# A change to a kernel

A Trainium2 kernel in Tile. Each change is traced through the code before it is run; then its result is given, and at the end why.

## The inputs

From the reference program:

~~~python
D_MODEL = 1024
BATCH = 1
SEQ = 1024
DEPTH = 1
CHUNK = 64
Q_BLOCK = 128
HEAD_DIM = 64
N_HEADS_FOX = 8
N_HEADS_DSA = 8
IDX_HEADS = 8
IDX_DIM = 64
TOPK_MAX = 256
ROPE_THETA = 10000.0
N_GROUPS = 4
EXPERTS_PER_GROUP = 8
N_EXPERTS = N_GROUPS * EXPERTS_PER_GROUP
TOP_K_INNER = 2
D_EXPERT = 512
EPS = 1e-6
W_FOX = N_HEADS_FOX * HEAD_DIM
W_DSA = N_HEADS_DSA * HEAD_DIM
IN_SPLITS = (W_FOX, W_FOX, W_FOX, N_HEADS_FOX,
             W_DSA, HEAD_DIM, HEAD_DIM,
             IDX_HEADS * IDX_DIM, IDX_DIM, IDX_HEADS,
             D_MODEL, D_MODEL)
IN_COLS = 3 * W_FOX + N_HEADS_FOX + W_DSA + 2 * HEAD_DIM + IDX_HEADS * IDX_DIM + IDX_DIM + IDX_HEADS + 2 * D_MODEL
kernel_name = 'streaming_hybrid_fox_dsa_hmoe_block'
~~~

The reference program's inputs, by name, type and shape:

~~~text
x: float32 [1, 1024, 1024]
c: float32 [1, 1024]
positions: int32 [1, 1024]
ada_w: float32 [1, 1024, 6144]
ada_b: float32 [1, 6144]
norm1_g: float32 [1, 1024]
norm2_g: float32 [1, 1024]
w_in: float32 [1, 1024, 4816]
b_fgt: float32 [1, 8]
b_gate: float32 [1, 2048]
qn_fox: float32 [1, 64]
kn_fox: float32 [1, 64]
qn_dsa: float32 [1, 64]
kn_dsa: float32 [1, 64]
w_proj_fox: float32 [1, 512, 1024]
w_proj_dsa: float32 [1, 512, 1024]
w_out: float32 [1, 1024, 1024]
router_w_grp: float32 [1, 1024, 4]
router_b_grp: float32 [1, 4]
router_w_exp: float32 [1, 1024, 32]
router_b_exp: float32 [1, 32]
exp_w1: float32 [1, 32, 1024, 512]
exp_w3: float32 [1, 32, 1024, 512]
exp_w2: float32 [1, 32, 512, 1024]
~~~

## The kernel

This version passes the check below. Parts that the changes do not touch are left out, as marked.

~~~python
import math
from contextlib import ExitStack
import concourse.bass as bass
import concourse.tile as tile
from concourse import mybir
from concourse._compat import with_exitstack
import concourse._compat as _compat
def _quiet(msg, *args, **kwargs):
    pass
_compat.warn_once_per_call_stack = _quiet
_compat.log.warn_once_per_call_stack = _quiet
bass.log.warn_once_per_call_stack = _quiet
F32 = mybir.dt.float32
F32R = mybir.dt.float32r
BF = mybir.dt.bfloat16
F16 = mybir.dt.float16
I32 = mybir.dt.int32
U32 = mybir.dt.uint32
AF = mybir.ActivationFunctionType
OP = mybir.AluOpType
AX = mybir.AxisListType
PSUM = bass.MemoryType.PSUM
P = 128
T = 1024
D = 1024
NT = T // P
KD = D // P
HD = 64
H = 8
CH = 64
NE = 32
NG = 4
DE = 512
EPS = 1e-6
NEG = -1.0e30
LOW = -3.0e38
C_FQ, C_FK, C_FV, C_FL = 0, 512, 1024, 1536
# ... lines 38 to 43 stand in the diff
_TWO_PI = (6.28125, 0.0019340515136718750, 1.2556659146e-06)
@with_exitstack
def kernel_body(ctx, tc, x, c, positions, ada_w, ada_b, norm1_g, norm2_g, w_in, b_fgt, b_gate,
                      qn_fox, kn_fox, qn_dsa, kn_dsa, w_proj_fox, w_proj_dsa, w_out,
                      rw_grp, rb_grp, rw_exp, rb_exp, w1, w3, w2, out, dbg=None):
    nc = tc.nc
    V, A, G, PE = nc.vector, nc.scalar, nc.gpsimd, nc.tensor
    SY = nc.sync
    dbg = dbg or {}
# ... lines 53 to 62 left out
    class Feed:
# ... lines 64 to 68 left out
        def put(self, gen, delay=0):
            self.queue.append([self.u + delay, gen])
        def one(self, force=False):
            for it in sorted(self.queue, key=lambda it: it[0]) if force else self.queue:
                if it not in self.active and (force or it[0] <= self.u):
                    self.active.append(it)
# ... lines 75 to 88 left out
        def unit(self, ns):
# ... lines 90 to 94 left out
            while self.search and self.budget > 0:
                g = self.search.pop(0)
                ns = next(g, None)
                if ns is not None:
                    self.budget -= ns
                    self.search.append(g)
# ... lines 101 to 105 left out
        def drain_search(self):
            while self.search:
                g = self.search.pop(0)
                if next(g, None) is not None:
                    self.search.append(g)
    feed = Feed()
    def bc(ap, shape):
        return ap.to_broadcast(shape)
    def hi_lo(hi, lo, src, ea=A, eb=V):
        if ea is A:
            A.activation(hi, src, AF.Copy)
        else:
            ea.tensor_copy(hi, src)
        eb.tensor_tensor(lo, src, hi.bitcast(F32), op=OP.subtract)
    def mm3(ps, lh, ll, rh, rl, first, last):
        PE.matmul(ps, lh, rh, start=first, stop=False)
        PE.matmul(ps, lh, rl, start=False, stop=False)
        PE.matmul(ps, ll, rh, start=False, stop=last)
    def rsqrt(dst, src, tmp, scale, bias):
        V.tensor_scalar(tmp[0], src, scale, bias, op0=OP.mult, op1=OP.add)
        A.activation(tmp[1], tmp[0], AF.Ln)
        A.activation(dst, tmp[1], AF.Exp, scale=-0.5)
        V.scalar_tensor_tensor(tmp[1], dst, -0.5, tmp[0], op0=OP.mult, op1=OP.mult)
        V.tensor_tensor(tmp[1], tmp[1], dst, op=OP.mult)
        V.scalar_tensor_tensor(dst, tmp[1], 1.5, dst, op0=OP.add, op1=OP.mult)
    def col(ap, n):
        return ap.rearrange("o (j p) -> p (o j)", p=P)
    cp = ctx.enter_context(tc.tile_pool(name="consts", bufs=1))
    jp = cp.tile([P, P], I32, name="jp")
    G.iota(jp, pattern=[[1, P]], base=0, channel_multiplier=-1)
    ident = cp.tile([P, P], F32, name="ident")
    V.tensor_scalar(ident, jp, 0.0, None, op0=OP.is_equal)
    identb = cp.tile([P, P], BF, name="identb")
    V.tensor_copy(identb, ident)
    ones = cp.tile([P, P], F32, name="ones")
    V.memset(ones, 1.0)
    causal = cp.tile([P, P], BF, name="causal")
    V.tensor_scalar(causal, jp, 0.0, NEG, op0=OP.is_gt, op1=OP.mult)
    bgc = cp.tile([P, 16], F32, name="bgc")
    rfq = cp.tile([P, NT, H], F32, name="rfq")
    rdq = cp.tile([P, NT, H], F32, name="rdq")
    dr = ctx.enter_context(tc.tile_pool(name="dr", bufs=1, space=bass.MemoryType.DRAM))
    fq_d = dr.tile([T, 512], F32, name="fq_d")
    dq_d = dr.tile([T, 512], F32, name="dq_d")
    fsum_d = dr.tile([H, T], F32, name="fsum_d")
    h2_d = dr.tile([T, D], F32, name="h2_d")
    gate_d = dr.tile([2 * D, T], F32, name="gate_d")
    mf_d = dr.tile([D, T], F32, name="mf_d")
    mp = ctx.enter_context(tc.tile_pool(name="modp", bufs=1))
    cz = mp.tile([P, KD, 32], F32, name="cz")
    G.memset(cz, 0.0)
# ... lines 157 to 162 left out
    dkh = kvp.tile([P, T], F32R, name="dkh")
    dkl = kvp.tile([P, T], F32R, name="dkl")
# ... lines 165 to 167 left out
    hh = hp.tile([P, KD, T], F32R, name="hh")
    hl = hp.tile([P, KD, T], F32R, name="hl")
    sP = ExitStack()
    sA = ExitStack()
    sa = sA.enter_context(tc.tile_pool(name="sa", bufs=2))
    pt0 = sP.enter_context(tc.tile_pool(name="pt0", bufs=4, space=PSUM))
# ... lines 174 to 177 left out
    def load_x(i):
        if i < NT:
            xts[i] = sa.tile([P, D], F32, name="xt", bufs=NT)
            SY.dma_start(xts[i], x[i * P:(i + 1) * P, :])
    def load_ada(n):
        c0 = n % 2 * D + n // 2 * 256
        src = ada_w[:, c0:c0 + 256].rearrange("(k p) f -> p k f", p=P)
        if 3 <= n < 7:
            adas[n] = []
            for f in (slice(0, 4), slice(4, 8)):
                w = sa.tile([P, D], F32, name="xt", bufs=NT).rearrange("p (k f) -> p k f", k=4)
# ... lines 189 to 199 left out
    posi = sa.tile([P, NT], I32, name="posi", bufs=1)
# ... lines 201 to 203 left out
    SY.dma_start(bcol.rearrange("p a k -> p (a k)"), col(ada_b[:, 0:2 * D], 16))
# ... lines 205 to 213 left out
    def row_load(ap, n, name):
        t = cp.tile([P, n], F32, name=name)
        SY.dma_start(t, bass.AP(tensor=ap.tensor, offset=ap.offset, ap=[[0, P], [1, n]]))
        return t
    csig = sa.tile([P, KD], F32, name="csig", bufs=1)
    A.activation(csig, craw, AF.Exp, scale=-1.0)
    V.tensor_scalar(csig, csig, 1.0, None, op0=OP.add)
    V.reciprocal(csig, csig)
    V.tensor_tensor(cz[:, :, 0], craw, csig, op=OP.mult)
    def ada_cols(w, n, bias, dst, pool1, name1, pool2, name2, work):
        ps = pool1.tile([P, 512], F32, name=name1)
        for k in range(KD):
            q = k % 4
            PE.matmul(ps[q * 32:(q + 1) * 32, :n], cz[:, k, :], w[:, k, :], start=k < 4, stop=k >= 4)
        rows = work.tile([P, 512], F32, name="rows")
        A.activation(rows[:, :n], ps[:, :n], AF.Copy)
        yield
        ps2 = pool2.tile([P, 512], F32, name=name2)
        PE.matmul(ps2[:, :n], ones, rows[:, :n], start=True, stop=False)
        PE.matmul(ps2[:, :n], ones[0:1, :], bias, start=False, stop=True)
        A.activation(dst, ps2[:, :n], AF.Copy)
    xT = aq.tile([P, KD, T], F32, name="xT", bufs=1)
    def norm_x(i):
        xs_ = [xts.pop(i), xts.pop(i + 1)]
        st = sa.tile([P, 4, 2], F32, name="stA")
        for j, xt in enumerate(xs_):
            jx = sa.tile([P, D], BF, name="jx", bufs=1)
            A.activation(jx, xt, AF.Square, accum_out=st[:, 0, j:j + 1])
        yield
        rsqrt(st[:, 1], st[:, 0], (st[:, 2], st[:, 3]), 1.0 / D, EPS)
        V.tensor_scalar(xs_[0], xs_[0], st[:, 1, 0:1], None, op0=OP.mult)
        G.tensor_tensor(xs_[1], xs_[1], bc(st[:, 1, 1:2], [P, D]), op=OP.mult)
        yield
        tps = []
        for j, xt in enumerate(xs_):
            for g in range(2):
                tp = pt0.tile([P, 4, P], F32, name="tp0")
                for q in range(4):
                    k = g * 4 + q
                    PE.transpose(tp[:, q, :], xt[:, k * P:(k + 1) * P], ident)
                tps.append(tp)
        load_ada(3 + i // 2)
        for j in range(2):
            t = slice((i + j) * P, (i + j + 1) * P)
# ... lines 258 to 275 left out
    def rope_tables():
        inv = sa.tile([P, 32], F32, name="inv", bufs=1)
        for j in range(32):
            G.memset(inv[:, j:j + 1], float(_INV_FREQ[j]))
# ... lines 280 to 282 left out
        V.tensor_tensor(ang, bc(posf[:, :, None], [P, NT, 32]), bc(inv[:, None, :], [P, NT, 32]), op=OP.mult)
        nf = sa.tile([P, NT, 32], F32, name="nf", bufs=1)
        ni = sa.tile([P, NT, 32], I32, name="ni", bufs=1)
        V.tensor_scalar(nf, ang, 1.0 / (2 * math.pi), None, op0=OP.mult)
# ... lines 287 to 292 left out
        V.tensor_scalar(ang, ang, math.pi / 2, None, op0=OP.add)
        V.tensor_scalar(sin, ang, math.pi, -2 * math.pi, op0=OP.is_gt, op1=OP.mult)
        V.tensor_tensor(ang, ang, sin, op=OP.add)
# ... lines 296 to 303 left out
    def products(k):
        for i in range(NT):
            t = slice(i * P, (i + 1) * P)
            mm3(ps0[i // 2][:, i % 2, :208], hh[:, k, t], hl[:, k, t], w0h[:, k], w0l[:, k],
                k == 0 and i % 2 == 0, k == KD - 1 and i % 2 == 1)
    def shift_scale(m):
        rows = []
        for n in (2 * m, 2 * m + 1):
            w = adas.pop(n)
            pa = pt0.tile([P, 4, P], F32, name="tp0")
# ... lines 314 to 318 left out
            rows.append(sa.tile([P, 2, P], F32, name="rows"))
# ... lines 320 to 337 left out
    rows = shift_scale(0)
# ... lines 339 to 341 left out
    rows = shift_scale(1)
# ... lines 343 to 345 left out
    rows = shift_scale(2)
# ... lines 347 to 349 left out
    rows = shift_scale(3)
# ... lines 351 to 355 left out
    V.tensor_tensor(knf, knf, qnf, op=OP.mult)
# ... lines 357 to 417 left out
    ptb = pB.enter_context(tc.tile_pool(name="ptB", bufs=2, space=PSUM))
    psx = pB.enter_context(tc.tile_pool(name="psB", bufs=3, space=PSUM))
    def tokens(c0, post, tiles=range(NT)):
        tiles = list(tiles)
# ... lines 422 to 436 left out
        bufs = 1 if name == "t1" else 2
        feed.take(name, bufs)
        return wk.tile([P, H, HD], F32, name=name, bufs=bufs)
    def rope(dst, src, n, i=None, eng=G):
# ... lines 441 to 451 left out
        V.tensor_tensor(d4, s4, c4, op=OP.mult)
# ... lines 453 to 456 left out
    def dup_keys(src, dh, dl, lag):
        sps = []
        for g in range(6):
# ... lines 460 to 469 left out
            if g > 0 and g < 5:
                sp = sps[g - 1]
                tp = ptb.tile([P, 2, 2, P], F32, name="tpB")
# ... lines 473 to 488 left out
    def misc_rest():
# ... lines 490 to 503 left out
        yield from rope(kr, kw, NT, eng=V)
# ... lines 505 to 513 left out
        V.tensor_tensor(ft, fl, ft, op=OP.min)
        A.activation(ft, ft, AF.Exp)
        A.activation(ft, ft, AF.Ln, bias=1.0)
        V.scalar_tensor_tensor(fl, fl, 0.0, ft, op0=OP.min, op1=OP.subtract)
# ... lines 518 to 520 left out
        for g in range(2):
            tp = ptb.tile([P, 4, P], F32, name="tpB")
# ... lines 523 to 531 left out
    xs = sX.enter_context(tc.tile_pool(name="xs", bufs=1, side="right"))
# ... lines 533 to 536 left out
    def turned_heads(src, stack, dst):
# ... lines 538 to 543 left out
        for g in range(2):
            tp = ptb.tile([P, 4, P], F32, name="tpB")
# ... lines 546 to 593 left out
    def select(tiles):
# ... lines 595 to 597 left out
        cnt = xs.tile([P, m], F32, name="cnt_", bufs=2)
# ... lines 599 to 631 left out
    def spread(gen):
        def post(i, ps):
            g = gen(i, ps)
            feed.put(g, next(g) or 0)
        return post
# ... lines 637 to 644 left out
        V.tensor_reduce(dst, sq, axis=AX.X, op=OP.add)
# ... lines 646 to 678 left out
    def gate_chunk(j, after=None):
# ... lines 680 to 765 left out
    def last_gates(q):
# ... lines 767 to 773 left out
        if q == 2:
            feed.drain()
            box.append(fox_turn(units[0], ptb.tile([P, 2, 2, P], F32, name="tpB"),
# ... lines 777 to 787 left out
        live = [[0.0, n, g, max(1.0, float(tot))] for n, (g, tot) in enumerate(streams)]
# ... lines 789 to 851 left out
    wf = fw.enter_context(tc.tile_pool(name="wkF", bufs=2, side="right"))
    psS = fw.enter_context(tc.tile_pool(name="psF", bufs=2, space=PSUM))
    psT = fw.enter_context(tc.tile_pool(name="ptF", bufs=3, space=PSUM))
# ... lines 855 to 889 left out
    def fox_values(u):
# ... lines 891 to 895 left out
        def values():
            j0, nj, pt_, done = ready.pop(0)
            clock.until(lambda: done)
            for j in range(nj):
                for e in range(2):
                    h = 2 * p + e
                    PE.matmul(pv[e * HD:(e + 1) * HD, :], vf[:, j0 + j, h * HD:(h + 1) * HD], pt_[:, j, e],
                              start=j0 + j == 0, stop=j0 + j == b)
            return 268 * nj
        for j0 in range(0, b + 1, 2):
            nj = min(2, b + 1 - j0)
            tp = psT.tile([P, 2, 2, P], F32, name="tpf")
            for j in range(nj):
                for e in range(2):
                    PE.transpose(tp[:, j, e, :], z[e][:, (j0 + j) * P:(j0 + j + 1) * P], ident)
            pt_ = wf.tile([P, 2, 2, P], F32, name="PTf", bufs=4)
            done = []
            evac(pt_[:, :nj], tp[:, :nj], done)
            ready.append((j0, nj, pt_, done))
# ... lines 915 to 919 left out
        t = slice(b * P, (b + 1) * P)
        hi_lo(ofh[:, p, t], ofl[:, p, t], pv, A, V)
    def proj_weights(w, dc, pool, split):
        cs = slice(dc * P, (dc + 1) * P)
# ... lines 924 to 931 left out
        hi_lo(h, l, r, A, G)
# ... lines 933 to 935 left out
    for s_ in range(len(units) + LAG):
        streams = []
        if s_ < len(units):
# ... lines 939 to 941 left out
            streams.append((fox_scores(u, units[s_ + 1] if s_ + 1 < len(units) else None), (u[1] + 1) * 218 + 540))
        if s_ == len(units) - 2:
            pw = {dc: proj_weights(w_proj_fox, dc, pwp, False) for dc in range(2)}
        if s_ >= LAG:
            u = units[s_ - LAG]
            streams.append((fox_values(u), (u[1] + 1) * 482))
# ... lines 948 to 951 left out
    def gate_load(wf, n, dc, t2):
        gt = wf.tile([P, 512], F32, name="gt", bufs=3)
        SY.dma_start(gt, gate_d[n * D + dc * P:n * D + (dc + 1) * P, t2 * 512:(t2 + 1) * 512])
# ... lines 955 to 957 left out
    psT = sD.enter_context(tc.tile_pool(name="ptS", bufs=2, space=PSUM))
    psV = sD.enter_context(tc.tile_pool(name="pvS", bufs=1, space=PSUM))
    psA = sD.enter_context(tc.tile_pool(name="paS", bufs=1, space=PSUM))
    def dsa_q(b):
        q = dl.tile([P, H, HD], F32, name="qd")
        SY.dma_start(q, dq_d[b * P:(b + 1) * P, :])
        V.tensor_tensor(q, q, bc(rdq[:, b, :, None], [P, H, HD]), op=OP.mult)
        st = dl.tile([P, H, 2, HD], F32, name="std")
        hi_lo(st[:, :, 0].bitcast(F32R), st[:, :, 1].bitcast(F32R), q, A, G)
        return st
    def dsa_turn(st):
        qT = dl.tile([P, H, P], F32R, name="qTd")
        for g in range(2):
            tp = psT.tile([P, 4, P], F32, name="tpd")
            for j in range(4):
                PE.transpose(tp[:, j, :], st[:, g * 4 + j], ident)
            A.activation(qT[:, g * 4:g * 4 + 4], tp, AF.Copy)
        return qT
    fw = ExitStack()
    wf = fw.enter_context(tc.tile_pool(name="wkP", bufs=2, side="right"))
    psM = fw.enter_context(tc.tile_pool(name="psP", bufs=4, space=PSUM))
    qs, turned = {}, {}
    for dc in range(KD):
        h, l = pw.pop(dc)
        gts = [gate_load(wf, 0, dc, t2) for t2 in range(2)]
        for t2 in range(2):
            t = slice(t2 * 512, (t2 + 1) * 512)
# ... lines 985 to 987 left out
            pr = wf.tile([P, 512], F32, name="pr")
            V.tensor_tensor(pr, ps, gts[t2], op=OP.mult)
            A.dma_start(mf_d[dc * P:(dc + 1) * P, t], pr)
# ... lines 991 to 994 left out
        if dc == 6:
            turned[0] = dsa_turn(qs.pop(0))
    fw.close()
    oSt.close()
    gmp = ctx.enter_context(tc.tile_pool(name="gmp", bufs=1, side="right"))
    gm = gmp.tile([P, 4 * D], F32, name="gm")
    oSt = ExitStack()
    odp = oSt.enter_context(tc.tile_pool(name="odT", bufs=1, side="right"))
    odh = odp.tile([P, 4, T], F32R, name="odh")
    odl = odp.tile([P, 4, T], F32R, name="odl")
    pwp = oSt.enter_context(tc.tile_pool(name="pwD", bufs=2, side="right"))
    fw = ExitStack()
    wf = fw.enter_context(tc.tile_pool(name="wkS", bufs=2, side="right"))
    psS = fw.enter_context(tc.tile_pool(name="psS", bufs=2, space=PSUM))
    def ada_rest(js):
        for j in js:
            w = wf.tile([P, KD, 256], F32, name="adw")
            c0 = 2 * D + j * 256
# ... lines 1013 to 1016 left out
            for _ in ada_cols(w, 256, br, gm[:, j * 256:(j + 1) * 256], psA, "pa", psA, "pa", wf):
                yield 1
            yield 1
    def dsa_scores(b):
# ... lines 1021 to 1023 left out
        qT = turned.pop(b)
        zs[b] = []
        for h in range(H):
            ps = psS.tile([P, T], F32, name="psd")
            for c0 in range(0, n, 512):
                w = min(512, n - c0)
                PE.matmul(ps[:, c0:c0 + w], qT[:, h], dkh[:, c0:c0 + w], start=True, stop=False)
                PE.matmul(ps[:, c0:c0 + w], qT[:, h], dkl[:, c0:c0 + w], start=False, stop=True)
# ... lines 1032 to 1034 left out
            if h == 5 and b + 1 < NT:
                turned[b + 1] = dsa_turn(qs.pop(b + 1))
                yield 860
    def dsa_values(b):
        z = zs.pop(b)
# ... lines 1040 to 1042 left out
        def values():
            j, pts, done = ready.pop(0)
            clock.until(lambda: len(done) == 2)
            for g in range(2):
                PE.matmul(pv[g * HD:(g + 1) * HD, :], dvt[:, j], pts[g], start=j == 0, stop=j == b)
            return 908
        for j in range(b + 1):
            pts, done = [], []
            for g in range(2):
                tp = psT.tile([P, 4, P], F32, name="tpd")
                for e in range(4):
                    PE.transpose(tp[:, e, :], z[g * 4 + e][:, j * P:(j + 1) * P], ident)
                pt_ = wf.tile([P, 4, P], F32, name="PTd", bufs=4)
                evac(pt_, tp, done)
                pts.append(pt_)
                yield 428
            ready.append((j, pts, done))
# ... lines 1060 to 1063 left out
        t = slice(b * P, (b + 1) * P)
        hi_lo(odh[:, :, t], odl[:, :, t], pv.rearrange("p (e t) -> p e t", e=4), A, V)
    for s_ in range(NT + 1):
        streams = []
        if s_ < NT:
            g = dsa_scores(s_)
            streams.append((g, (s_ + 1) * 109 * (H - 2) + 860))
            for _ in range(2 * (1 if s_ < 4 else 2)):
                clock.tick(next(g))
        if s_ > 0:
            streams.append((dsa_values(s_ - 1), s_ * 1764))
            streams.append((ada_rest((2 * s_ - 2, 2 * s_ - 1)), 6))
# ... lines 1076 to 1079 left out
    dump("gm", gm)
# ... lines 1081 to 1083 left out
    bp = ctx.enter_context(tc.tile_pool(name="blocks", bufs=RAWB))
    def block():
        return bp.tile([P, KD, P], F32, name="block")
    rtp2 = ctx.enter_context(tc.tile_pool(name="route", bufs=1))
# ... lines 1088 to 1092 left out
    wf = fw.enter_context(tc.tile_pool(name="wkM", bufs=2, side="right"))
# ... lines 1094 to 1096 left out
    def scaled_out(k):
        r = wr.tile([P, D], F32, name="wor")
        SY.dma_start(r, w_out[k * P:(k + 1) * P, :])
        G.tensor_tensor(r, r, gm[:, 0:D], op=OP.mult)
        raw_out[k] = r
    def split_out(k, pool):
        wos.append((pool.tile([P, D], F32R, name="woh"), pool.tile([P, D], F32R, name="wol")))
        hi_lo(*wos[k], raw_out.pop(k), A, V)
    mhs, mls = [], []
    for i in range(NT):
        mhs.append(block().bitcast(F32R))
        mls.append(block().bitcast(F32R))
    for dc in range(KD):
        h, l = pw.pop(dc)
        gts = []
        for t2 in range(2):
# ... lines 1113 to 1115 left out
            gts.append((gt, mf))
        for t2 in range(2):
            t = slice(t2 * 512, (t2 + 1) * 512)
# ... lines 1119 to 1124 left out
            for j in range(4):
                i = t2 * 4 + j
                hi_lo(mhs[i][:, dc], mls[i][:, dc], mf[:, j * P:(j + 1) * P], A, V if j % 2 else G)
# ... lines 1128 to 1134 left out
    wf = ho.enter_context(tc.tile_pool(name="wkO", bufs=2, side="right"))
# ... lines 1136 to 1139 left out
    psT = ho.enter_context(tc.tile_pool(name="ptO", bufs=2, space=PSUM))
    psR = ho.enter_context(tc.tile_pool(name="psR", bufs=2, space=PSUM))
    gn = wf.tile([P, D], F32, name="gn", bufs=1)
    A.dma_start(gn, bass.AP(tensor=norm2_g.tensor, offset=norm2_g.offset, ap=[[0, P], [1, D]]))
    V.scalar_tensor_tensor(gm[:, 2 * D:3 * D], gm[:, 2 * D:3 * D], 1.0, gn, op0=OP.add, op1=OP.mult)
# ... lines 1145 to 1147 left out
    rb = wf.tile([NG + NE, 1], F32, name="rb", bufs=1)
    A.dma_start(rb[0:NG], rb_grp.rearrange("o n -> n o"))
    A.dma_start(rb[NG:], rb_exp.rearrange("o n -> n o"))
    rev = cp.tile([P, NG + NE], F32, name="rev")
    G.iota(rev, pattern=[[-1, NG + NE]], base=64, channel_multiplier=0, allow_small_or_imprecise_dtypes=True)
    strict = cp.tile([P, P], BF, name="strict")
    V.tensor_scalar(strict, jp, 0.0, None, op0=OP.is_gt)
    onesb = cp.tile([P, P], BF, name="onesb")
    V.memset(onesb, 1.0)
# ... lines 1157 to 1169 stand in the diff
        m2 = wf.tile([P, 1], F32, name="m2")
        V.tensor_reduce(m2, tmp, axis=AX.X, op=OP.max)
        V.tensor_scalar(oh, tmp, m2, None, op0=OP.is_equal)
    def route(i, lg):
        sm = wf.tile([P, 8], F32, name="smr")
        gmax, gsum, e1, e2, ex, den = (sm[:, j:j + 1] for j in range(6))
        tmp = wf.tile([P, NE], F32, name="rtmp")
        go = wf.tile([P, NG], F32, name="go")
        V.tensor_reduce(gmax, lg[:, :NG], axis=AX.X, op=OP.max)
        first_max(go, lg[:, :NG], gmax, tmp[:, :NG], rev[:, :NG])
        V.tensor_scalar(tmp[:, :NG], lg[:, :NG], gmax, None, op0=OP.subtract)
# ... lines 1181 to 1183 left out
        V.tensor_tensor(el.rearrange("p (g j) -> p g j", g=NG), lg[:, NG:].rearrange("p (g j) -> p g j", g=NG),
                        bc(go[:, :, None], [P, NG, NE // NG]), op=OP.add)
        o1 = wf.tile([P, NE], F32, name="o1")
        o2 = wf.tile([P, NE], F32, name="o2")
        V.tensor_reduce(e1, el, axis=AX.X, op=OP.max)
        first_max(o1, el, e1, tmp, rev[:, :NE])
        V.scalar_tensor_tensor(el, o1, 2 * NEG, el, op0=OP.mult, op1=OP.add)
        V.tensor_reduce(e2, el, axis=AX.X, op=OP.max)
        first_max(o2, el, e2, tmp, rev[:, :NE])
        V.tensor_tensor(ex, e2, e1, op=OP.subtract)
        A.activation(ex, ex, AF.Exp)
        V.scalar_tensor_tensor(den, ex, 1.0, gsum, op0=OP.add, op1=OP.mult)
        V.reciprocal(den, den)
        V.tensor_tensor(ex, ex, den, op=OP.mult)
        V.tensor_tensor(member[:, i], o1, o2, op=OP.add)
        V.tensor_scalar(o2, o2, ex, None, op0=OP.mult)
        V.scalar_tensor_tensor(o1, o1, den, o2, op0=OP.mult, op1=OP.add)
        for part in range(3):
            V.tensor_copy(pay[:, i, :, 2 + part], o1)
            if part < 2:
                V.tensor_tensor(o1, o1, pay[:, i, :, 2 + part], op=OP.subtract)
        yield 9000
# ... lines 1206 to 1219 stand in the diff
        e, w, q = pieces[state["nd"]]
        r = block()
        r = r.rearrange("p k f -> p (k f)")
        if w < 2:
            src = (w1, w3)[w][e, q * 256:(q + 1) * 256, :].rearrange("(k p) f -> p k f", p=P)
            SY.dma_start(r.rearrange("p (k f) -> p k f", k=2), src)
        else:
            SY.dma_start(r, w2[e, q * P:(q + 1) * P, :])
        raws[state["nd"]] = r
        state["nd"] += 1
    def finish_tile(i, ps, xt):
        t = slice(i * P, (i + 1) * P)
        yield 0
        V.tensor_tensor(xt, ps, xt, op=OP.add)
# ... lines 1234 to 1236 left out
        hx = wf.tile([P, D], F32, name="hx")
        A.activation(hx, xt, AF.Square, accum_out=sm[:, 0:1])
        yield 1200
        rsqrt(sm[:, 1:2], sm[:, 0:1], (sm[:, 2:3], sm[:, 3:4]), 1.0 / D, EPS)
        V.scalar_tensor_tensor(hx, xt, sm[:, 1:2], gm[:, 2 * D:3 * D], op0=OP.mult, op1=OP.mult)
        G.tensor_tensor(hx, hx, gm[:, D:2 * D], op=OP.add)
        A.dma_start(h2_d[t, :], hx)
        yield 7500
        hT2 = wf.tile([P, KD, P], F32, name="hT2", bufs=1)
        for g in range(2):
            tp = psT.tile([P, 4, P], F32, name="tpo")
            for j in range(4):
                k = g * 4 + j
                PE.transpose(tp[:, j, :], hx[:, k * P:(k + 1) * P], ident)
            A.activation(hT2[:, g * 4:g * 4 + 4], tp, AF.Copy)
        yield 1200
        pl = psR.tile([P, P], F32, name="pl")
        for k in range(KD):
            PE.matmul(pl[:NG + NE, :], rw[:, k], hT2[:, k], start=k == 0, stop=k == KD - 1)
# ... lines 1256 to 1259 left out
        PE.transpose(pl[:, :NG + NE], lt, ident[:NG + NE, :NG + NE])
# ... lines 1261 to 1264 left out
    def out_tile(i, ps):
        for n in range(2):
            f = slice(n * 512, (n + 1) * 512)
# ... lines 1268 to 1271 left out
    def load_xt(i):
        if i < NT:
            xts[i] = wf.tile([P, D], F32, name="xt2")
# ... lines 1275 to 1277 left out
    for i in range(NT):
        ps = psO.tile([P, D], F32, name="pso")
# ... lines 1280 to 1284 left out
    clock.flush()
    if "h2" in dbg:
        hb = wf.tile([P, NT, D // 4], F32, name="hb", bufs=1)
        for q in range(4):
            SY.dma_start(hb, h2_d[:, q * 256:(q + 1) * 256].rearrange("(t p) f -> p t f", p=P))
            SY.dma_start(dbg["h2"][:, q * 256:(q + 1) * 256].rearrange("(t p) f -> p t f", p=P), hb)
    cnt = rtp2.tile([P, NE], F32, name="cnt")
    pr = psR.tile([P, P], F32, name="pl")
    for j in range(NT):
# ... lines 1294 to 1312 stand in the diff
    psT = mo.enter_context(tc.tile_pool(name="ptE", bufs=2, space=PSUM))
    psA = mo.enter_context(tc.tile_pool(name="paE", bufs=3, space=PSUM))
    psY = mo.enter_context(tc.tile_pool(name="pyE", bufs=1, space=PSUM))
    psI = mo.enter_context(tc.tile_pool(name="piE", bufs=1, space=PSUM))
    def piece_convert():
        n = state["nc"]
        while state["nd"] < len(pieces) and state["nd"] < n + RAWB:
            piece_dma()
        r = raws.pop(n)
        h = cve.tile([P, 1024], F32R, name="eh")
        l = cve.tile([P, 1024], F32R, name="el_")
        hi_lo(h, l, r, A, G if n % 3 == 1 else V)
        parts[pieces[n]] = (h, l)
        state["nc"] += 1
    order = {key: n for n, key in enumerate(pieces)}
    def need(key):
        n = order[key]
        while state["nc"] <= min(n + AHEAD, len(pieces) - 1):
# ... lines 1331 to 1365 stand in the diff
        for q in range(4):
            h, l = need((e, w, q))
            for kk in range(2):
                k = q * 2 + kk
                f = slice(kk * 512, (kk + 1) * 512)
                mm3(ps, gh[:, k], gl[:, k], h[:, f], l[:, f], k == 0, k == KD - 1)
        return ps
    def swiglu(pa, pb):
        sa_ = wm.tile([P, 512], F32, name="sl")
        A.activation(sa_, pa, AF.Silu)
        hd = wm.tile([P, 512], F32, name="hd")
        V.tensor_tensor(hd, sa_, pb, op=OP.mult)
        return hd
    def hidden(hd):
        tp = psT.tile([P, 4, P], F32, name="tpe")
        for j in range(4):
            PE.transpose(tp[:, j, :], hd[:, j * P:(j + 1) * P], ident)
        th = wm.tile([P, 4, P], F32R, name="th")
        tl = wm.tile([P, 4, P], F32R, name="tl")
        hi_lo(th, tl, tp, A, V)
        return th, tl
    def down(e, th, tl):
        py = psY.tile([P, D], F32, name="py")
        for q in range(4):
            h, l = need((e, 2, q))
            for n in range(2):
# ... lines 1392 to 1457 stand in the diff
                SY.dma_start(w1t, w1[bass.ds(e, 1), :, :].rearrange("o (k p) f -> p (o k) f", p=P))
# ... lines 1459 to 1477 stand in the diff
                    for j in range(4):
                        k = g * 4 + j
                        PE.transpose(tp[:, j, :], hg[:, k * P:(k + 1) * P], ident)
                    V.tensor_copy(ht[:, g * 4:g * 4 + 4], tp)
                pab = []
                for w in (w1t, w3t):
                    ps = pg_.tile([P, 512], F32, name="pabg", bufs=2)
                    for k in range(KD):
                        PE.matmul(ps, ht[:, k], w[:, k], start=k == 0, stop=k == KD - 1)
                    pab.append(ps)
                hd = wg.tile([P, 512], F32, name="hdg")
                A.activation(hd, pab[0], AF.Silu)
                V.tensor_tensor(hd, hd, pab[1], op=OP.mult)
                tp = pg_.tile([P, 4, P], F32, name="tpg")
                for j in range(4):
                    PE.transpose(tp[:, j, :], hd[:, j * P:(j + 1) * P], ident)
                th = wg.tile([P, 4, P], F32, name="thg")
                V.tensor_copy(th, tp)
                py = pg_.tile([P, D], F32, name="pyg")
                for n in range(2):
                    for q in range(4):
# ... lines 1499 to 1514 stand in the diff
def kernel(**inputs):
    import numpy as _np
    import concourse.bacc as _bacc
    from concourse.bass_utils import run_bass_kernel_spmd as _run
    nc = _bacc.Bacc("TRN2", target_bir_lowering=False, num_devices=1)
    arrays, args = {}, []
    for name in _INS:
        a = _np.ascontiguousarray(inputs[name])
        arrays[f"in_{name}"] = a
        args.append(nc.dram_tensor(f"in_{name}", a.shape, mybir.dt.from_np(a.dtype), kind="ExternalInput").ap())
    args.append(nc.dram_tensor("out_0", (1, T, D), F32, kind="ExternalOutput").ap())
# ... lines 1526 to 1529 left out
~~~

## The check

Each version is built for the chip and then run in the instruction-level simulator with its race detector on. The run must end, and the outputs must be finite and agree with the reference within bounds. A version can fail by a data race, a semaphore race, a deadlock, NaN or inf, wrong values, a read of memory that it has not written, or a refusal by the build. The simulator fills memory that was never written with NaN and refuses most reads of bytes that still belong to an earlier tile. Tile gives a tile its slot at its first write; tiles of one tag take their slots in the order in which the code first writes them, while other ready work may be reordered; a deadlock over slots is found when the kernel is built.

## Change 1, to the kernel above

~~~diff
--- before.py
+++ after.py
@@ -38,6 +38,7 @@
 C_DQ, C_DK, C_DV = 1544, 2056, 2120
 C_IQ, C_IK, C_IW = 2184, 2696, 2760
 C_GF, C_GD = 2768, 3792
+FAR, NONE = 4096, 32
 RAWB, CONVB, AHEAD = 16, 7, 4
 NK, NRAW, LATE = 10, 4, 3
 _INV_FREQ = [10000.0 ** (-j / 32) for j in range(32)]
@@ -1157,13 +1158,13 @@
     member = rtp2.tile([P, NT, NE], BF, name="member")
     rank = rtp2.tile([P, NT, NE], F32, name="rank")
     pay = rtp2.tile([P, NT, NE, 5], BF, name="pay")
-    tcol = rtp2.tile([P, NT], F32, name="tcol")
-    G.iota(tcol, pattern=[[-P, NT]], base=P - 1, channel_multiplier=-1, allow_small_or_imprecise_dtypes=True)
+    far = cp.tile([P, P], BF, name="far")
+    V.tensor_scalar(far, ident, -float(FAR), None, op0=OP.mult)
     pidx = rtp2.tile([P, 1], F32, name="pidx")
     G.iota(pidx, pattern=[[0, 1]], base=0, channel_multiplier=1, allow_small_or_imprecise_dtypes=True)
     V.tensor_copy(pay[:, :, :, 0], bc(pidx[:, :, None], [P, NT, NE]))
     for i in range(NT):
-        G.memset(pay[:, i, :, 1], float(i))
+        G.memset(pay[:, i, :, 1], float(i - NONE))
     def first_max(oh, v, mx, tmp, rv):
         V.tensor_scalar(tmp, v, mx, None, op0=OP.is_ge)
         V.tensor_tensor(tmp, tmp, rv, op=OP.mult)
@@ -1206,14 +1207,16 @@
         pr = psR.tile([P, P], F32, name="pl")
         for j in range(i):
             PE.matmul(pr[:, :NE], onesb, member[:, j], start=j == 0, stop=False)
-        PE.matmul(pr[:, :NE], strict, member[:, i], start=i == 0, stop=True)
-        V.tensor_copy(rank[:, i], pr[:, :NE])
+        PE.matmul(pr[:, :NE], strict, member[:, i], start=i == 0, stop=False)
+        PE.matmul(pr[:, :NE], far, member[:, i], start=False, stop=True)
+        V.tensor_scalar(rank[:, i], pr[:, :NE], float(FAR), None, op0=OP.add)
     pieces = []
-    for e in range(NE + 1):
-        if e < NE:
-            pieces += [(e, 0, q) for q in range(4)] + [(e, 1, q) for q in range(4)]
-        if e > 0:
-            pieces += [(e - 1, 2, q) for q in range(4)]
+    experts = [e + j * (NE // 2) for e in range(NE // 2) for j in range(2)]
+    for n in range(NE + 1):
+        if n < NE:
+            pieces += [(experts[n], w, q) for w in range(2) for q in range(4)]
+        if n > 0:
+            pieces += [(experts[n - 1], 2, q) for q in range(4)]
     state = dict(nd=0, nc=0)
     raws, parts = {}, {}
     def piece_dma():
@@ -1294,19 +1297,18 @@
         PE.matmul(pr[:, :NE], onesb, member[:, j], start=j == 0, stop=j == NT - 1)
     V.tensor_copy(cnt, pr[:, :NE])
     ho.close()
-    slot = rtp2.tile([P, NT, NE], F32, name="slot")
-    other = rtp2.tile([P, NT, NE], F32, name="other")
-    iot = rtp2.tile([P, P], F32, name="iot")
-    G.iota(iot, pattern=[[1, P]], base=0, channel_multiplier=0, allow_small_or_imprecise_dtypes=True)
-    def slots(dst, nm, rk, mem, fill, tc_b):
-        V.tensor_tensor(nm, rk, tc_b, op=OP.add)
-        V.tensor_tensor(dst, nm, fill, op=OP.is_ge)
-        V.scalar_tensor_tensor(nm, nm, 1.0, dst, op0=OP.add, op1=OP.mult)
-        V.tensor_scalar(nm, nm, -1.0, None, op0=OP.add)
-        V.tensor_tensor(dst, rk, nm, op=OP.subtract)
-        V.tensor_tensor(dst, dst, mem, op=OP.mult)
-        V.tensor_tensor(dst, dst, nm, op=OP.add)
-    slots(slot, other, rank, member, bc(cnt[:, None, :], [P, NT, NE]), bc(tcol[:, :, None], [P, NT, NE]))
+    NP = NE // 2
+    key = [rtp2.tile([P, P], F32, name=f"key{j}") for j in range(2)]
+    G.iota(key[0], pattern=[[1, P]], base=0, channel_multiplier=0, allow_small_or_imprecise_dtypes=True)
+    G.iota(key[1][:, :64], pattern=[[1, 64]], base=0, channel_multiplier=0, allow_small_or_imprecise_dtypes=True)
+    G.iota(key[1][:, 64:], pattern=[[-1, 64]], base=127, channel_multiplier=0, allow_small_or_imprecise_dtypes=True)
+    room = rtp2.tile([P, NE], F32, name="room")
+    V.memset(room[:, :NP], float(P))
+    V.tensor_scalar(room[:, NP:], cnt[:, :NP], -1.0, 192.0, op0=OP.mult, op1=OP.add)
+    V.tensor_scalar(room[:, NP:], room[:, NP:], 128.0, 64.0, op0=OP.min, op1=OP.max)
+    rk2 = rtp2.tile([P, NT, NP], F32, name="rk2")
+    V.tensor_tensor(rk2, rank[:, :, NP:], bc(room[:, None, NP:], [P, NT, NP]), op=OP.is_ge)
+    V.scalar_tensor_tensor(rk2, rk2, float(FAR), rank[:, :, NP:], op0=OP.mult, op1=OP.add)
     mo = ExitStack()
     wm = mo.enter_context(tc.tile_pool(name="wkE", bufs=2))
     cve = mo.enter_context(tc.tile_pool(name="cvE", bufs=CONVB))
@@ -1331,35 +1333,61 @@
             piece_convert()
         return parts.pop(key)
     out_rows = out
-    def onehot(slot_e):
-        oh = wm.tile([P, NT, P], BF, name="oh")
-        V.tensor_tensor(oh, bc(iot[:, None, :], [P, NT, P]), bc(slot_e, [P, NT, P]), op=OP.is_equal)
-        return oh
-    def tokens_of(oh, pay_e):
-        pi = psI.tile([P, 8], F32, name="pinfo")
+    def onehot(p):
+        ohs = []
+        for j, rk in enumerate((rank[:, :, p:p + 1], rk2[:, :, p:p + 1])):
+            oh = wm.tile([P, NT, P], BF, name=f"oh{j}", bufs=1)
+            V.tensor_tensor(oh, bc(key[j][:, None, :], [P, NT, P]), bc(rk, [P, NT, P]), op=OP.is_equal)
+            ohs.append(oh)
+        return ohs
+    def info_of(oh, pay_e, pi):
         for i in range(NT):
-            PE.matmul(pi[:, :5], oh[:, i], pay_e(i), start=i == 0, stop=i == NT - 1)
-        inf = wm.tile([P, 8], F32, name="inf", bufs=5)
-        V.tensor_copy(inf[:, :5], pi[:, :5])
-        ix = wm.tile([P, 1], I32, name="ix", bufs=5)
-        V.scalar_tensor_tensor(ix, inf[:, 1:2], float(P), inf[:, 0:1], op0=OP.mult, op1=OP.add)
-        V.tensor_tensor(inf[:, 5:6], inf[:, 2:3], inf[:, 3:4], op=OP.add)
-        V.tensor_tensor(inf[:, 5:6], inf[:, 5:6], inf[:, 4:5], op=OP.add)
-        return ix, inf[:, 5:6]
-    def gather(ix):
-        hg = wm.tile([P, D], F32, name="hg", bufs=3)
-        G.indirect_dma_start(out=hg, out_offset=None, in_=h2_d,
-                             in_offset=bass.IndirectOffsetOnAxis(ap=ix[:, :1], axis=0))
-        return hg
-    def spread(hg):
-        gh = wm.tile([P, KD, P], F32R, name="gh")
-        gl = wm.tile([P, KD, P], F32R, name="gl")
+            PE.matmul(pi, oh[:, i], pay_e(i), start=i == 0, stop=i == NT - 1)
+    def places(inf, ix, r):
+        V.scalar_tensor_tensor(inf[r, 5:6], inf[r, 1:2], float(P), inf[r, 0:1], op0=OP.mult, op1=OP.add)
+        V.tensor_scalar(ix[r, 0:1], inf[r, 5:6], float(NONE * P), None, op0=OP.add)
+        V.tensor_scalar(ix[r, 1:2], inf[r, 5:6], float(NONE * P), float(T - 1), op0=OP.add, op1=OP.min)
+    def weight(inf):
+        V.tensor_tensor(inf[:, 6:7], inf[:, 2:3], inf[:, 3:4], op=OP.add)
+        V.tensor_tensor(inf[:, 6:7], inf[:, 6:7], inf[:, 4:5], op=OP.add)
+        return inf[:, 6:7]
+    def tokens_of(p, ohs):
+        inf = [wm.tile([P, 8], F32, name=f"inf{j}") for j in range(2)]
+        ix = [wm.tile([P, 2], I32, name=f"ix{j}") for j in range(2)]
+        pi = psI.tile([P, 2, 8], F32, name="pinfo")
+        for j in range(2):
+            info_of(ohs[j], lambda i: pay[:, i, p + j * NP, :], pi[:, j, :5])
+        for j in range(2):
+            V.tensor_copy(inf[j][:, :5], pi[:, j, :5])
+        V.tensor_tensor(inf[0][64:, 0:2], inf[0][64:, 0:2], inf[1][64:, 0:2], op=OP.add)
+        places(inf[0], ix[0], slice(0, P))
+        places(inf[1], ix[1], slice(0, 64))
+        return ix, [weight(inf[j]) for j in range(2)]
+    def gather(dst, ix):
+        G.indirect_dma_start(out=dst, out_offset=None, in_=h2_d,
+                             in_offset=bass.IndirectOffsetOnAxis(ap=ix, axis=0))
+    def gather_pair(ix):
+        hx = wm.tile([P, D], F32, name="hg0", bufs=1)
+        gather(hx, ix[0][:, 1:2])
+        hy = wm.tile([P, D], F32, name="hg1", bufs=1)
+        gather(hy[:64], ix[1][:64, 1:2])
+        return hx, hy
+    def spread(hx, hy):
+        gh = wm.tile([P, KD, 256], F32R, name="gh", bufs=1)
+        gl = wm.tile([P, KD, 256], F32R, name="gl", bufs=1)
         for g in range(2):
+            f = slice(g * 4, g * 4 + 4)
             tp = psT.tile([P, 4, P], F32, name="tpe")
             for j in range(4):
                 k = g * 4 + j
-                PE.transpose(tp[:, j, :], hg[:, k * P:(k + 1) * P], ident)
-            hi_lo(gh[:, g * 4:g * 4 + 4], gl[:, g * 4:g * 4 + 4], tp, A, V)
+                PE.transpose(tp[:, j, :], hx[:, k * P:(k + 1) * P], ident)
+            hi_lo(gh[:, f, :P], gl[:, f, :P], tp, A, V)
+        tp = psT.tile([P, 4, P], F32, name="tpe").rearrange("p a (b c) -> p (a b) c", b=2)
+        for k in range(KD):
+            PE.transpose(tp[:, k], hy[:64, k * P:(k + 1) * P], ident[:64, :64])
+        hi_lo(gh[:, :, P:192], gl[:, :, P:192], tp, A, V)
+        for g in (gh, gl):
+            G.tensor_copy(g[:, :, 192:], g[:, :, 64:P])
         return gh, gl
     def up(e, w, gh, gl):
         ps = psA.tile([P, 512], F32, name="pab")
@@ -1392,66 +1420,74 @@
                 f = slice(n * 512, (n + 1) * 512)
                 mm3(py[:, f], th[:, q], tl[:, q], h[:, f], l[:, f], q == 0, q == 3)
         return py
-    def emit(py, w, ix):
-        ys = wm.tile([P, D], F32, name="ys")
+    def scatter(ix, ys):
+        G.indirect_dma_start(out=out_rows, out_offset=bass.IndirectOffsetOnAxis(ap=ix, axis=0), in_=ys,
+                             in_offset=None, compute_op=OP.add, bounds_check=T - 1, oob_is_err=False)
+    def weighed(py, w, name):
+        ys = wm.tile([P, D], F32, name=name, bufs=1)
         V.scalar_tensor_tensor(ys, py, w, gm[:, 3 * D:4 * D], op0=OP.mult, op1=OP.mult)
-        G.indirect_dma_start(out=out_rows, out_offset=bass.IndirectOffsetOnAxis(ap=ix[:, :1], axis=0),
-                             in_=ys, in_offset=None, compute_op=OP.add, bounds_check=T - 1, oob_is_err=False)
-    hots, info, rows, hT3 = {}, {}, {}, {}
-    def stage(e):
-        if e + 1 < NE:
-            hots[e + 1] = onehot(slot[:, :, e + 1:e + 2])
-        if 0 <= e < NE:
-            info[e] = tokens_of(hots.pop(e), lambda i: pay[:, i, e, :])
-            rows[e] = gather(info[e][0])
-    for e in range(-1, 3):
-        stage(e)
-    hT3[0] = spread(rows.pop(0))
+        return ys
+    hots, info, rows, sides, ysum = {}, {}, {}, {}, None
+    def stage(p):
+        if p < NP:
+            info[p] = tokens_of(p, hots.pop(p))
+            rows[p] = gather_pair(info[p][0])
+        if p + 1 < NP:
+            hots[p + 1] = onehot(p + 1)
+    def spread_pair(p):
+        gs = spread(*rows.pop(p))
+        for j in range(2):
+            sides[2 * p + j] = [g[:, :, j * P:(j + 1) * P] for g in gs]
+    hots[0] = onehot(0)
+    stage(0)
+    spread_pair(0)
     hd = None
-    for e in range(NE + 1):
-        if e < NE:
-            pa = up(e, 0, *hT3[e])
-        if e > 0:
+    for n in range(NE + 1):
+        p, j = divmod(n, 2)
+        if n < NE:
+            pa = up(experts[n], 0, *sides[n])
+        if n > 0:
             tt = hidden(hd)
-        if e < NE:
-            pb = up(e, 1, *hT3.pop(e))
-            stage(e + 3)
-            if e + 1 < NE:
-                hT3[e + 1] = spread(rows.pop(e + 1))
-        if e > 0:
-            py = down(e - 1, *tt)
-            ix, w = info.pop(e - 1)
-            emit(py, w, ix)
-        if e < NE:
+        if n < NE:
+            pb = up(experts[n], 1, *sides.pop(n))
+            if j == 0:
+                stage(p + 1)
+            elif p + 1 < NP:
+                spread_pair(p + 1)
+        if n > 0:
+            py = down(experts[n - 1], *tt)
+            if j == 1:
+                ysum = weighed(py, info[p][1][0], "ys0")
+            else:
+                ix, w = info.pop(p - 1)
+                ys = weighed(py, w[1], "ys1")
+                V.tensor_tensor(ysum[64:], ysum[64:], ys[64:], op=OP.add)
+                scatter(ix[0][:, 0:1], ysum)
+                scatter(ix[1][:64, 0:1], ys[:64])
+        if n < NE:
             hd = swiglu(pa, pb)
     mo.close()
+    rest = rtp2.tile([P, NE], F32, name="rest")
+    V.tensor_tensor(rest, cnt, room, op=OP.subtract)
     cnti = rtp2.tile([P, NE + 1], I32, name="cnti")
-    V.tensor_copy(cnti[:, :NE], cnt)
+    V.tensor_copy(cnti[:, :NE], rest)
     cmx = rtp2.tile([P, 1], F32, name="cmx")
-    V.tensor_reduce(cmx, cnt, axis=AX.X, op=OP.max)
+    V.tensor_reduce(cmx, rest, axis=AX.X, op=OP.max)
     V.tensor_copy(cnti[:, NE:], cmx)
     def more(r):
         go = ExitStack()
         wg = go.enter_context(tc.tile_pool(name=f"wkG{r}", bufs=1))
         pg_ = go.enter_context(tc.tile_pool(name=f"pgG{r}", bufs=1, space=PSUM))
         with tc.For_i(0, NE, 1) as e:
-            ce = nc.values_load(cnti[0:1, bass.ds(e, 1)], min_val=0, max_val=T)
+            ce = nc.values_load(cnti[0:1, bass.ds(e, 1)], min_val=-T, max_val=T)
             with tc.If(ce > r * P):
                 rk = wg.tile([P, NT, 1], F32, name="rk")
-                mb = wg.tile([P, NT, 1], F32, name="mb")
                 py_ = wg.tile([P, NT, 1, 5], BF, name="pyl")
-                fill = wg.tile([P, 1], F32, name="fill")
+                low = wg.tile([P, 1], F32, name="low")
                 V.tensor_copy(rk, rank[:, :, bass.ds(e, 1)])
-                V.tensor_copy(mb, member[:, :, bass.ds(e, 1)])
                 V.tensor_copy(py_, pay[:, :, bass.ds(e, 1), :])
-                V.tensor_copy(fill, cnt[:, bass.ds(e, 1)])
-                V.tensor_scalar(fill, fill, float(-r * P), float(P), op0=OP.add, op1=OP.min)
-                sl = wg.tile([P, NT, 1], F32, name="sl")
-                nm = wg.tile([P, NT, 1], F32, name="nm")
-                rr = wg.tile([P, NT, 1], F32, name="rr")
-                V.tensor_scalar(rr, rk, float(-r * P), None, op0=OP.add)
-                slots(sl, nm, rk, mb, bc(fill[:, :, None], [P, NT, 1]), tcol[:, :, None])
-                V.scalar_tensor_tensor(sl, mb, float(-r * P), sl, op0=OP.mult, op1=OP.add)
+                V.tensor_copy(low, room[:, bass.ds(e, 1)])
+                V.tensor_scalar(rk, rk, low, float(-r * P), op0=OP.subtract, op1=OP.add)
                 w1t = wg.tile([P, KD, DE], F32, name="w1t")
                 w3t = wg.tile([P, KD, DE], F32, name="w3t")
                 w2t = wg.tile([P, DE // P, D], F32, name="w2t")
@@ -1459,19 +1495,16 @@
                 SY.dma_start(w3t, w3[bass.ds(e, 1), :, :].rearrange("o (k p) f -> p (o k) f", p=P))
                 SY.dma_start(w2t, w2[bass.ds(e, 1), :, :].rearrange("o (k p) f -> p (o k) f", p=P))
                 oh = wg.tile([P, NT, P], BF, name="ohg")
-                V.tensor_tensor(oh, bc(iot[:, None, :], [P, NT, P]), bc(sl, [P, NT, P]), op=OP.is_equal)
+                V.tensor_tensor(oh, bc(key[0][:, None, :], [P, NT, P]), bc(rk, [P, NT, P]), op=OP.is_equal)
                 pi = pg_.tile([P, 8], F32, name="pig")
-                for i in range(NT):
-                    PE.matmul(pi[:, :5], oh[:, i], py_[:, i, 0, :], start=i == 0, stop=i == NT - 1)
+                info_of(oh, lambda i: py_[:, i, 0, :], pi[:, :5])
                 inf = wg.tile([P, 8], F32, name="infg")
+                ix = wg.tile([P, 2], I32, name="ixg")
                 V.tensor_copy(inf[:, :5], pi[:, :5])
-                ix = wg.tile([P, 1], I32, name="ixg")
-                V.scalar_tensor_tensor(ix, inf[:, 1:2], float(P), inf[:, 0:1], op0=OP.mult, op1=OP.add)
-                V.tensor_tensor(inf[:, 5:6], inf[:, 2:3], inf[:, 3:4], op=OP.add)
-                V.tensor_tensor(inf[:, 5:6], inf[:, 5:6], inf[:, 4:5], op=OP.add)
+                places(inf, ix, slice(0, P))
+                wt = weight(inf)
                 hg = wg.tile([P, D], F32, name="hgg")
-                G.indirect_dma_start(out=hg, out_offset=None, in_=h2_d,
-                                     in_offset=bass.IndirectOffsetOnAxis(ap=ix[:, :1], axis=0))
+                gather(hg, ix[:, 1:2])
                 ht = wg.tile([P, KD, P], F32, name="htg")
                 for g in range(2):
                     tp = pg_.tile([P, 4, P], F32, name="tpg")
@@ -1499,16 +1532,15 @@
                         PE.matmul(py[:, n * 512:(n + 1) * 512], th[:, q], w2t[:, q, n * 512:(n + 1) * 512],
                                   start=q == 0, stop=q == 3)
                 ys = wg.tile([P, D], F32, name="ysg")
-                V.scalar_tensor_tensor(ys, py, inf[:, 5:6], gm[:, 3 * D:4 * D], op0=OP.mult, op1=OP.mult)
-                G.indirect_dma_start(out=out_rows, out_offset=bass.IndirectOffsetOnAxis(ap=ix[:, :1], axis=0),
-                                     in_=ys, in_offset=None, compute_op=OP.add, bounds_check=T - 1, oob_is_err=False)
+                V.scalar_tensor_tensor(ys, py, wt, gm[:, 3 * D:4 * D], op0=OP.mult, op1=OP.mult)
+                scatter(ix[:, 0:1], ys)
         go.close()
-        if r < NT - 1:
+        if r + 1 < NT:
             with tc.If(top > (r + 1) * P):
                 more(r + 1)
-    top = nc.values_load(cnti[0:1, NE:NE + 1], min_val=0, max_val=T)
-    with tc.If(top > P):
-        more(1)
+    top = nc.values_load(cnti[0:1, NE:NE + 1], min_val=-T, max_val=T)
+    with tc.If(top > 0):
+        more(0)
 _INS = ['x', 'c', 'positions', 'ada_w', 'ada_b', 'norm1_g', 'norm2_g', 'w_in', 'b_fgt', 'b_gate',
         'qn_fox', 'kn_fox', 'qn_dsa', 'kn_dsa', 'w_proj_fox', 'w_proj_dsa', 'w_out',
         'router_w_grp', 'router_b_grp', 'router_w_exp', 'router_b_exp', 'exp_w1', 'exp_w3', 'exp_w2']
~~~

### Trace

1. Hunks in order.
   - Constants: `FAR, NONE = 4096, 32`.
   - `tcol` goes. `far` (bf16 [P,P], pool `cp`) arrives. `pay` column 1 becomes `i - NONE`.
   - Rank: a third matmul with `far` into `pr`, then `+FAR` on the copy out of PSUM.
   - `pieces` follows `experts` = 0,16,1,17,…
   - `slot`, `other`, `iot`, `slots` go. `key0`, `key1`, `room`, `rk2` arrive in `rtp2`.
   - Per pair: tags `oh0/oh1`, `inf0/inf1`, `ix0/ix1`, `hg0/hg1`, `gh/gl` at 256 columns, `pinfo` [P,2,8], a third `tpe` tile in `spread`.
   - Two scatters per pair from `ys0`, `ys1`; a new loop schedule.
   - `rest`, `more(0)`, and `min_val=-T`.

2. Rank. `far` is -4096 on the diagonal, exact in bf16. `far.T @ member` gives -4096 for a member, so after `+FAR` a member holds its rank and a non-member holds 4096 + rank. For i=0 the `strict` matmul has `start=True` and `far` accumulates. For i=3 the start is at j=0 and `far` closes the group. `ident` is written before `far` reads it. Non-members exceed every key.

3. Do the two experts of a pair collide in the shared rows? `room` for B is min(max(192 - cntA, 64), 128), and `rk2` adds 4096 where rank >= room. `key1` columns 64..127 hold 127..64, so rank r >= 64 of B lands in row 191 - r. The largest admitted r is room - 1, giving row 192 - room. With cntA=70, room is 122 and the lowest B row is 70, while A uses 0..69. With cntA=20, room is 128 and the lowest row is 64. With cntA=150, room is 64 and B has no shared rows. The rows are disjoint.

4. Token numbers. An occupied row gives (i-32)*128 + p, and `places` adds 4096, which makes i*128 + p. An empty row gives 0 + 4096 = 4096. Column 1 is clamped to 1023 for gathers. Column 0 stays 4096 for scatters, which `bounds_check=T - 1, oob_is_err=False` drops. Repeated destinations matter for an accumulating scatter: the Trainium skill's DMA page says that only one addend of a repeated index lands. Live rows are distinct tokens and empty ones are out of range, so none repeats. `inf[0][64:, 0:2]` plus `inf[1][64:, 0:2]` adds a value and zero, with both inputs starting at partition 64.

5. Weights. `weight` sums columns 2..4 of each `inf` separately, so a B row has weight 0 in `inf0`. `ys0` is then 0 there, and `ysum[64:] + ys[64:]` restores B's share. The unused rows of `py` come from token 1023's finite data. `ys[:64]` goes out through `ix[1][:64, 0:1]`, the only rows of `ix1` written. Nothing reads rows 64 and up of `hg1` or `ix1`.

6. `pinfo`. Group j=0 runs eight matmuls into columns 0..4 and stops; group j=1 starts in the same bank and clears its bits. The Trainium skill's PSUM page says a first matmul clears bits, not data, so j=0's finished sums stay, and the copies read both afterwards.

7. `spread`. The third tile viewed as [P,8,64] is 2048 bytes, one bank. `PE.transpose(tp[:, k], hy[:64, …], ident[:64, :64])` takes 64 rows to [128,64]. `hi_lo` fills columns 128..191 and `G.tensor_copy` moves 64..127 to 192..255, SBUF to SBUF, legal for GpSimd. B's side is 128..255: its first 64 tokens, then the shared rows, matching `key1`. The low part reads PSUM once and SBUF once, which is legal for VectorE.

8. Loop order. n=0: `up(0,0)`, `up(0,1)`, `stage(1)`, `swiglu`. n=1: `up(16,0)`, `hidden`, `up(16,1)`, `spread_pair(1)`, `down(0)`, `ys0`. n=2: `up(1,…)`, `stage(2)`, `down(16)`, `ys1`, both scatters. n=31 has p=15 and makes no further spread. n=32 has p=16, j=0 and pops `info[15]`. `pieces` lists `experts[n]` w=0, w=1, then `experts[n-1]` w=2, the order in which `need` is called. `gh` with one slot is rewritten at n=1 after both `up` calls on `sides[1]`.

9. Do `inf` and `ix` deadlock with two slots? At n=2, `stage(2)` wants a third `inf1` while `info[0]` is still needed by `weighed(py, w[1], "ys1")` later in the code. The write of `inf1` for pair 2 must wait for that `weighed` call, and `ix0`, `ix1` for the two scatters. Those depend on `down(16)`, whose inputs are `tt` (made before `stage(2)`) and weight pieces, on `py`, and on `ysum` from n=1. None needs `inf`, `ix`, `hg` or `oh` of pair 2.

10. Continuing step 9: could a shared tag close the cycle? `tpe` is next written by `hidden` at n=3 and `spread_pair(2)` at n=3, after these. `pinfo` for pair 2 is held until its copies, but no release depends on it. `oh0/oh1` of pair 3 wait only for pair 2's matmuls, already able to run. `hg0` of pair 2 needs `spread_pair(1)`, from n=1. Ready work may move ahead of the blocked copy, so this costs overlap and forms no cycle.

11. `ys0`: written at n=1, released by the scatter at n=2, rewritten at n=3. `ys1`: n=2, then n=4. Both close in code order.

12. Space in `wm`: `oh` 4096 before and after; `hg` 12288 to 8192; `gh/gl` 16384 both; `ys` 8192 both. The pool shrinks. `rtp2` loses 2592 bytes of `slot`, `other`, `iot`, `tcol` and gains 1792. `cp` gains 256, a small growth.

13. Leftovers. `rest = cnt - room` is positive only for overflow. In `more(r)`, `rk - low - r*P` puts an overflow token at 0..127; a non-member stays at least 4096 - 128 - 896 = 3072, off the keys. `room` and `rank` outlive `mo.close()` because they are in `rtp2`. A negative `rest` becomes a negative register, declared by `min_val=-T`; how the builder treats a negative bound is not printed. Even if a body ran needlessly, all its indices would be 4096 and dropped.

14. Names: `key` the list is shadowed only inside the comprehension of `order` and as the parameter of `need`; `onehot` and `more` see the list. `places`, `weight`, `scatter` and `info_of` are defined before `more`.

15. Weighing. The riskiest new access is the third live `inf`/`ix` in two slots, closed because `down(experts[n - 1], *tt)` and its scatters need nothing from the new stage. Remaining doubt lies in the negative register bound and the column-strided `ix` offsets. No printed line gives a fault, so a pass is expected.

Verdict before the run: it passes the check (chance of passing: 80 in 100).

### Result

The version deadlocked.

~~~text
DeadlockException: Deadlock detected!
Tile inf1_11089 (needed by I-11110, InstTensorCopy from kernel.py::1361) is waiting for a slot of tag 'inf1' (without tag= or offset=, a tile's tag is its name) of pool 'wkE' (bufs=2); all of that tag's slots are held by inf1_10546, inf1_10741.
Tile eh_11235 (needed by I-11237, InstActivation from kernel.py::117) is waiting for a slot of tag 'eh' (without tag= or offset=, a tile's tag is its name) of pool 'cvE' (bufs=7); all of that tag's slots are held by eh_11137, eh_11149, eh_11161, eh_11173, eh_11199, eh_11211, eh_11223.
Tile block_11147 (needed by I-11148, InstDMACopy from kernel.py::1228) is waiting for a slot of tag 'block' (without tag= or offset=, a tile's tag is its name) of pool 'blocks' (bufs=16); all of that tag's slots are held by block_10861, block_10873, block_10885, block_10927, block_10939, block_10951, block_10963, block_10982, block_10994, block_11006, block_11018, block_11040, block_11052, block_11064, block_11076, block_11135.
If the tiles on a line above must be live at the same time, raise bufs= for their tag or give some of them another tag.
  line 1558, in kernel: with tile.TileContext(nc) as tc:
~~~

## Trying a fix

`inf1_11089` (I-11110, the copy in `tokens_of`) needs a third slot. `stage(2)` at n=2 writes pair 2 while pair 1 is live and pair 0 awaits `weighed(py, w[1], "ys1")`, later in that pass. The other lines show VectorE did not pass the copy. `block_11147` is piece 48, needing piece 32's slot; `eh_11137` holds piece 32's high half, so its VectorE subtract in `hi_lo` is outstanding. `eh_11235` waits behind seven conversions. The change's `inf{j}` tiles, two slots instead of five, set this off. `ix0` and `ix1` have the same slip: their pair 0 scatters also follow `stage(2)`. Three slots for both lists cover three pairs; `inf0` needs only two but shares a line. Moving `stage` would undo the lookahead.

~~~diff
--- before.py
+++ after.py
@@ -1353,6 +1353,6 @@
         return inf[:, 6:7]
     def tokens_of(p, ohs):
-        inf = [wm.tile([P, 8], F32, name=f"inf{j}") for j in range(2)]
-        ix = [wm.tile([P, 2], I32, name=f"ix{j}") for j in range(2)]
+        inf = [wm.tile([P, 8], F32, name=f"inf{j}", bufs=3) for j in range(2)]
+        ix = [wm.tile([P, 2], I32, name=f"ix{j}", bufs=3) for j in range(2)]
         pi = psI.tile([P, 2, 8], F32, name="pinfo")
         for j in range(2):
~~~

At `stage(p + 1)` only pairs p-1, p and p+1 are live, so three slots let the copies and `places` run before the older pair's `weighed` and scatters. Every other single-slot tag in the pair loop is rewritten after its last use in code order. Four small extra slots fit beside the shrunken `oh`-to-`ys` set. Remaining risk is the offsets in two-column `ix` and `min_val=-T`. Chance of passing: 77 in 100.

The patched version passed the check.

The pass confirms that three slots end the deadlock; the patched version was not run on a chip. The patch cures the fault and keeps the whole change, giving up only a little SBUF. `inf0`'s third slot is not needed, and no run tested the `ix` slots alone. "Moving `stage` would undo the lookahead" is false: placed after the scatters, it would still precede `spread_pair(p + 1)`, with a shorter lead.

## Why change 1 failed

Where an engine must issue its instructions in the order written, as under `tc.manual_schedule()`, a tag's lifetimes must fit its `bufs` in code order when the releasing read, or an instruction that it waits for, is on the same engine as the waiting write and later in the code; here the scheduler did not move that read ahead. The rule comes from the code and the deadlock message. Before the change, explicit slot counts on `inf` and `ix` matched the depth of the lookahead.

On a chip. The build stops while the instructions are being ordered, so no program exists and nothing reaches a chip.

The trace in hindsight. Step 9 found the place and saw the third `inf1`, but closed it by data dependence alone: "None needs `inf`, `ix`, `hg` or `oh` of pair 2". Step 10 then rested on "Ready work may move ahead of the blocked copy", without checking which engine the release runs on. Step 15 repeated the claim, calling the riskiest access closed.

The diff itself showed the need. The removed lines had `name="inf", bufs=5` and `name="ix", bufs=5`, which match `stage(e + 3)` running before `info.pop(e - 1)`: five live entries. The new schedule keeps three, and the new lines set no `bufs`, so the pool's two apply. Step 9 names the right tags: `inf0` of pair 0 is finished at n=1 by `ys0`, so `inf1`, `ix0` and `ix1` are the ones short of a slot. The byte counts in step 12 and the ranges in steps 3 and 13 recount correctly.

Step 15's other doubts, the negative register bound and the column-strided `ix` offsets, did not fail the check in the patched version.

To carry over. When a change drops an explicit `bufs` or reschedules producer and consumer, count the tiles live in code order at each first write. If the releasing read, or an instruction that it waits for, stands later on the same engine than the write that waits, do not count on it being moved ahead.
